# A change to a kernel

A Trainium2 kernel in Tile for eight cores. Each change is traced through the code before it is run; then its result is given, and at the end why.

## The inputs

From the reference program:

~~~python
D_MODEL = 1024
BATCH = 1
SEQ = 1024
DEPTH = 2
CHUNK = 64
N_META = 16
N_MIXERS = 2
EPS = 1e-6
GLA_HEADS = 4
GLA_KEY = D_MODEL // 2
GLA_DK = GLA_KEY // GLA_HEADS
GLA_DV = D_MODEL // GLA_HEADS
GLA_GATE_RANK = 16
GLA_TAU = 16.0
GLA_IN = 2 * GLA_KEY + 2 * D_MODEL
ATT_HEADS = 8
ATT_HEAD_DIM = D_MODEL // ATT_HEADS
KV_LATENT = 256
IDX_HEADS = 8
IDX_DIM = 64
TOPK_MAX = 256
Q_BLOCK = 128
DSA_IN = ATT_HEADS * ATT_HEAD_DIM + KV_LATENT + IDX_HEADS * IDX_DIM + IDX_DIM + IDX_HEADS
REL_BUCKETS = 32
REL_MAX_DIST = 128
D_FF = -(-(8 * D_MODEL) // (3 * 256)) * 256
N_GLA = (DEPTH + 1) // 2
N_DSA = DEPTH // 2
kernel_name = "hybrid_gla_dsa_streaming_trunk"
_drawn_inputs = setup_float32
def setup_float32(seed: int = 0) -> dict:
    key = jax.random.key(0)
    ks = jax.random.split(key, 20)
    nrm = lambda k, shape, fan_in: jax.random.normal(k, shape, jnp.float32) * fan_in ** -0.5
    gain = lambda k, shape: 1.0 + 0.05 * jax.random.normal(k, shape, jnp.float32)
    return {
        "x": jax.random.normal(ks[0], (BATCH, SEQ, D_MODEL), jnp.float32),
        "meta": jax.random.normal(ks[1], (N_META, D_MODEL), jnp.float32),
        "norm_mix": gain(ks[2], (DEPTH, D_MODEL)),
        "norm_ffn": gain(ks[3], (DEPTH, D_MODEL)),
        "norm_final": gain(ks[4], (D_MODEL,)),
        "gla_w_in": nrm(ks[5], (N_GLA, D_MODEL, GLA_IN), D_MODEL),
        "gla_w_a1": nrm(ks[6], (N_GLA, D_MODEL, GLA_GATE_RANK), D_MODEL),
        "gla_w_a2": nrm(ks[7], (N_GLA, GLA_GATE_RANK, GLA_KEY), GLA_GATE_RANK),
        "gla_b_a": 0.1 * jax.random.normal(ks[8], (N_GLA, GLA_KEY), jnp.float32),
        "gla_g_out": gain(ks[9], (N_GLA, D_MODEL)),
        "gla_w_out": nrm(ks[10], (N_GLA, D_MODEL, D_MODEL), D_MODEL),
        "dsa_w_in": nrm(ks[11], (N_DSA, D_MODEL, DSA_IN), D_MODEL),
        "dsa_g_kv": gain(ks[12], (N_DSA, KV_LATENT)),
        "dsa_w_uk": nrm(ks[13], (N_DSA, ATT_HEADS, KV_LATENT, ATT_HEAD_DIM), KV_LATENT),
        "dsa_w_uv": nrm(ks[14], (N_DSA, ATT_HEADS, KV_LATENT, ATT_HEAD_DIM), KV_LATENT),
        "dsa_w_out": nrm(ks[15], (N_DSA, ATT_HEADS * ATT_HEAD_DIM, D_MODEL), ATT_HEADS * ATT_HEAD_DIM),
        "rel_bias": 0.5 * jax.random.normal(ks[16], (REL_BUCKETS, ATT_HEADS), jnp.float32),
        "ffn_w_in": nrm(ks[17], (DEPTH, D_MODEL, 2 * D_FF), D_MODEL),
        "ffn_w_out": nrm(ks[18], (DEPTH, D_FF, D_MODEL), D_FF),
    }
def setup_float32(seed=0):
    import zlib
    import numpy as np
    out = dict(_drawn_inputs(seed))
    spreads = {}
    factors = {'dsa_g_kv': 6.639}
    for name, (base, spread) in spreads.items():
        noise = np.random.default_rng([zlib.crc32(name.encode()), seed]).standard_normal(out[name].shape)
        drawn = base * np.exp(spread * noise) if base else spread * noise
        out[name] = __import__('jax').numpy.asarray(drawn.astype(out[name].dtype))
    for name, factor in factors.items():
        out[name] = (out[name] * factor).astype(out[name].dtype)
    return out
def setup_inputs():
    return {k: jnp.asarray(v).astype(jnp.bfloat16) for k, v in setup_float32(0).items()}
~~~

## The kernel

This version passes the check below. Parts that the changes do not touch are left out, as marked.

~~~python
import ml_dtypes
import numpy as np
import concourse.bass as bass
import concourse.tile as tile
from concourse import mybir
F32 = mybir.dt.float32
F32R = mybir.dt.float32r
BF = mybir.dt.bfloat16
F16 = mybir.dt.float16
AF = mybir.ActivationFunctionType
ALU = mybir.AluOpType
AX = mybir.AxisListType
D = 1024
FF = 2816
EPS = 1e-6
NR = 12
BIG = 1.0e30
GROUPS = [list(range(8))]
LNEXP = "natural_log_exp_and_others"
# ... lines 20 to 36 left out
def _constants():
    p = np.arange(128)
    ident = np.eye(128, dtype=np.float32)
# ... lines 40 to 54 left out
def kernel(tc, ins, outs):
    nc = tc.nc
    V, S, G, T, Y = nc.vector, nc.scalar, nc.gpsimd, nc.tensor, nc.sync
    pack, per, kcv, oh = _constants()
    pack_d = nc.inline_tensor(pack, "c_pack")
    per_d = nc.inline_tensor(per, "c_per")
    kc_d = nc.inline_tensor(kcv, "c_kc")
    oh_d = nc.inline_tensor(oh, "c_oh")
    pid = Y.partition_id()
    hd = pid // 2
    half = pid % 2
    vhd = V.partition_id() // 2
    gpid = G.partition_id()
    x, meta = ins["x"], ins["meta"]
    out = outs[0]
    import contextlib
    with contextlib.ExitStack() as top:
        cst = top.enter_context(tc.sbuf_pool(name="cst", bufs=1))
        ffp = top.enter_context(tc.sbuf_pool(name="ffp", bufs=4))
        wk = top.enter_context(tc.sbuf_pool(name="wk", bufs=1))
        dram = top.enter_context(tc.tile_pool(name="dram", bufs=1, space=bass.MemoryType.DRAM))
        def ctile(shape, dt, name):
            return cst.tile(shape, dt, name=name)
        S.preload_act_table_set(LNEXP)
        cp = ctile([128, 386], F32, "cp")
        ident, umat, jmat, ind = cp[:, 0:128], cp[:, 128:256], cp[:, 256:384], cp[:, 384:386]
        percore = ctile([128, 4], F32, "percore")
        qch, is_a, is_b = percore[:, 0:1], percore[:, 1:2], percore[:, 2:3]
        identb = ctile([128, 128], BF, "identb")
        identh = ctile([128, 128], F16, "identh")
        jb = ctile([128, 128], BF, "jb")
        onesf = ctile([128, 128], F32, "onesf")
# ... lines 87 to 131 stand in the diff
            Y.dma_start(out=xo[64:128, :], in_=x[0, bass.ds(pid * 64 + 512, 64), :])
            Y.dma_start(out=mo[:], in_=meta[bass.ds(pid * 2, 2), :])
            wgo = cst.tile([128, 8, D], BF, name="wgo", tag="wo")
            Y.dma_start(out=wgo[:], in_=ins["gla_w_out"][0].rearrange("(k p) c -> p k c", p=128))
# ... lines 136 to 220 stand in the diff
            dec = pa.tile([128, 8], F32, name="dec")
            S.activation(dec[:], totp[:], AF.Exp, scale=1.0 / 16.0)
            cum = pa.tile([128, 8], F32, name="cum")
# ... lines 224 to 329 stand in the diff
                    comb[:].rearrange("p s a e w -> p s (a e w)"),
                    remote_sem=cc.sems[0],
# ... lines 332 to 344 stand in the diff
        wd = pw2.tile([128, 8, 1864], BF, name="wd")
        src = ins["dsa_w_in"][0].rearrange("(k p) c -> p k c", p=128)
        wkd = pw2.tile([128, 8, 128], BF, name="wkd")
        uk = pw2.tile([128, 8, 2, 128], BF, name="uk")
        ohs = pw2.tile([32, 2080], BF, name="ohs")
# ... lines 350 to 353 left out
        bias = pw1.tile([128, 8, 1040], BF, name="bias")
        ukT = pw1.tile([128, 8, 2, 128], BF, name="ukT")
        tabd = dram.tile([8, 2080], BF, name="tabd")
        def load_dsa():
            for r in range(2):
                Y.dma_start(out=wkd[:, :, r * 64 : r * 64 + 64], in_=src[:, :, 1792:1856])
            Y.dma_start(out=wd[:, :, 1280:1864], in_=src[:, :, 1280:1864])
            Y.dma_start(out=wd[:, :, 0:1280], in_=src[:, :, 0:1280])
            Y.dma_start(out=uk[:], in_=ins["dsa_w_uk"][0].rearrange("h (e p) d -> p h e d", p=128))
            Y.dma_start(out=uv[:], in_=ins["dsa_w_uv"][0].rearrange("h (e p) d -> p h e d", p=128))
            Y.dma_start(out=kc[:], in_=kc_d[0:1, :].to_broadcast([128, 1040]))
        with tc.psum_pool(name="psB", bufs=1) as ps:
            acc = ps.tile([128, 3, 512], F32, name="accB")
            rv = ogr[:].rearrange("p r (a e w) -> p r a e w", a=2, e=2)
# ... lines 368 to 378 left out
            for b in range(3):
                n = 3 if b < 2 else 2
                V.tensor_tensor(
# ... lines 382 to 384 left out
                    ALU.add,
                )
        def norm_T(pool, ps, ps_tag, src, gcol, ntok, precise, hi_out, lo_out, tg):
            big = dict(tag="rl", bufs=2) if tg == "d" else {}
            sq = pool.tile([128, 8, ntok], F32R, name="sq" + tg, **big)
            hg = pool.tile([128, 8, ntok], F32, name="hg" + tg, **big)
            S.activation(sq[:, 0:4, :], src[:, 0:4, :], AF.Square)
            V.tensor_tensor(sq[:, 4:8, :], src[:, 4:8, :], src[:, 4:8, :], ALU.mult)
            for k2 in range(4):
                G.tensor_tensor(
                    hg[:, 2 * k2 : 2 * k2 + 2, :],
                    src[:, 2 * k2 : 2 * k2 + 2, :],
                    gT[:, gcol + 2 * k2 : gcol + 2 * k2 + 2].unsqueeze(2).to_broadcast([128, 2, ntok]),
                    ALU.mult,
                )
            sp = ps.tile([128, ntok], F32, name="sp" + tg, tag=ps_tag, bufs=2 if ps_tag == "pj" else 1)
# ... lines 401 to 412 stand in the diff
                if precise:
                    V.tensor_tensor(hg[:, sl, :], hg[:, sl, :], yb, ALU.mult)
                    S.copy(hi_out[:, sl, :], hg[:, sl, :])
                    V.tensor_tensor(lo_out[:, sl, :], hg[:, sl, :], hi_out[:, sl, :], ALU.subtract)
                else:
                    V.tensor_tensor(hi_out[:, sl, :], hg[:, sl, :], yb, ALU.mult)
        def ffn_load(i, j):
            w = ffp.tile([128, 8, 2, 256], BF, name="fw", tag="fw")
            src = ins["ffn_w_in"][i].rearrange("(k p) c -> p k c", p=128)
            Y.dma_start(out=w[:, :, 0, :], in_=src[:, :, j * 256 : (j + 1) * 256])
            Y.dma_start(out=w[:, :, 1, :], in_=src[:, :, FF + j * 256 : FF + (j + 1) * 256])
            w2 = ffp.tile([128, 2, D], BF, name="fw2", tag="fw2")
            Y.dma_start(
                out=w2[:], in_=ins["ffn_w_out"][i, j * 256 : (j + 1) * 256, :].rearrange("(a p) c -> p a c", p=128)
# ... lines 427 to 433 left out
        G.dma_start(out=ohs[:], in_=oh_d[:, :])
        G.dma_start(out=rb[:], in_=ins["rel_bias"][:, :])
        with tc.sbuf_pool(name="pc", bufs=1) as pc, tc.sbuf_pool(name="pc2", bufs=3) as pc2, tc.psum_pool(
            name="psC", bufs=1
        ) as ps:
            hh = pc.tile([128, 8, 132], F16, name="hhc")
            hl = pc.tile([128, 8, 132], BF, name="hlc")
# ... lines 441 to 472 left out
            for h in range(8):
                for e in range(2):
                    tp = ps.tile([128, 128], BF, name="tpu", tag="sp")
                    T.transpose(tp[:], uk[:, h, e, :], identb[:])
                    V.tensor_copy(ukT[:, h, e, :], tp[:])
            pend = []
            for j in range(11):
                w = fl[j][0]
                gu = [ps.tile([128, 2, 132], F32, name=f"gu{s}", tag=f"gu{s}", bufs=2) for s in range(2)]
                for s in range(2):
                    for a in range(2):
                        for i, src in enumerate((hh, hl)):
                            for ko in range(8):
                                T.matmul(
                                    gu[s][:, a, :],
                                    w[:, ko, s, a * 128 : (a + 1) * 128],
                                    src[:, ko, :],
# ... lines 490 to 493 left out
                S.activation(sg[:], gu[0][:], AF.Silu)
                V.tensor_tensor(sg[:], sg[:], gu[1][:], ALU.mult)
                ahi = pc2.tile([128, 2, 132], BF, name="ahi", tag="ahi")
                alo = pc2.tile([128, 2, 132], BF, name="alo", tag="alo")
                S.copy(ahi[:], sg[:])
                V.tensor_tensor(alo[:], sg[:], ahi[:], ALU.subtract)
# ... lines 500 to 506 stand in the diff
                V.tensor_tensor(
                    hT2[:, 3 * b : 3 * b + n, :],
                    hT2[:, 3 * b : 3 * b + n, :],
                    acc[:, b, 0 : n * 132].rearrange("p (a w) -> p a w", a=n),
                    ALU.add,
                )
        oT = wk.tile([128, 8, 128], F16, name="oT")
        wdo = cst.tile([128, 8, D], BF, name="wdo", tag="wo")
        Y.dma_start(out=wdo[:], in_=ins["dsa_w_out"][0].rearrange("(k p) c -> p k c", p=128))
        with contextlib.ExitStack() as st:
            pd = st.enter_context(tc.sbuf_pool(name="pd", bufs=1))
            hh = pd.tile([128, 8, 132], F16, name="hhd")
            hl = pd.tile([128, 8, 132], BF, name="hld")
            hv = [t[:].rearrange("p k (a b) -> p k a b", a=2)[:, :, :, 0:64] for t in (hh, hl)]
            kall = pd.tile([128, 8, 264], BF, name="kall")
            call = pd.tile([128, 8, 264], F16, name="call")
            qlat = pd.tile([128, 2, 8, 128], F16, name="qlat")
            crow = pd.tile([128, 9, 256], F16, name="crow")
            sc = pd.tile([128, 1040], F32, name="sc")
            negm = pd.tile([128, 1040], F32, name="negm")
            with tc.psum_pool(name="psD", bufs=1) as ps:
                norm_T(pd, ps, "pj", hT2, 8, 132, True, hh, hl, "d")
# ... lines 529 to 533 left out
                S.copy(ks[:, 0, :], kp[:])
                V.tensor_tensor(ks[:, 1, :], kp[:], ks[:, 0, :], ALU.subtract)
                with tc.collective(replica_groups=GROUPS, shared_outs=[kall[:]], sems=1) as cc:
                    inc = cc.remote_dma_broadcast_einops(
                        kall[:], ks[:].rearrange("p a w -> p (a w)"), remote_sem=cc.sems[0], repeat="R p f -> S p R f"
                    )
                    cc.wait_inc(cc.sems[0], inc, acquire=[kall[:]])
                cpz = ps.tile([128, 2, 132], F32, name="cpz", tag="pj", bufs=2)
                for e in range(2):
                    for ko in range(8):
                        T.matmul(
                            cpz[:, e, :],
                            wd[:, ko, 1024 + e * 128 : 1152 + e * 128],
                            hh[:, ko, :],
                            start=ko == 0,
                            stop=ko == 7,
                        )
                csq = pd.tile([128, 2, 132], F32R, name="csq")
                S.activation(csq[:], cpz[:], AF.Square)
                cps = ps.tile([128, 132], F32, name="cps", tag="pj", bufs=2)
# ... lines 554 to 561 stand in the diff
                        cs[:, e, :], cpz[:, e, :], gT[:, 34 + e : 35 + e], cy[:], ALU.mult, ALU.mult
                    )
                with tc.collective(replica_groups=GROUPS, shared_outs=[call[:]], sems=1) as cc:
                    inc = cc.remote_dma_broadcast_einops(
                        call[:], cs[:].rearrange("p a w -> p (a w)"), remote_sem=cc.sems[0], repeat="R p f -> S p R f"
                    )
                    cc.wait_inc(cc.sems[0], inc, acquire=[call[:]])
                qi = pd.tile([128, 2, 4, 128], BF, name="qi")
                for j in range(4):
                    qp = ps.tile([128, 2, 64], F32, name="qpi", tag="pj", bufs=2)
                    for ko in range(8):
                        for i in range(2):
                            T.matmul(
                                qp[:],
# ... lines 576 to 580 left out
                    qpf = qp[:].rearrange("p a b -> p (a b)")
                    S.copy(qi[:, 0, j, :], qpf)
                    V.tensor_tensor(qi[:, 1, j, :], qpf, qi[:, 0, j, :], ALU.subtract)
# ... lines 584 to 622 left out
                for h in range(8):
                    qp = ps.tile([128, 2, 64], F32, name="qpa", tag="pj", bufs=2)
# ... lines 625 to 629 left out
                for h in range(8):
                    qp = ps.tile([128, 2, 128], F32, name="qpl", tag="pj", bufs=2)
# ... lines 632 to 635 left out
                pl = st.enter_context(tc.sbuf_pool(name="pl", bufs=1, side="right", reuse_waits="tile"))
# ... lines 637 to 701 left out
                for kt in range(8):
                    tp = ps.tile([128, 256], F16, name="tpc", tag="pj", bufs=2)
# ... lines 704 to 706 left out
                tp = ps.tile([128, 256], F16, name="tpc", tag="pj", bufs=2)
# ... lines 708 to 751 left out
        with contextlib.ExitStack() as st:
            pg = st.enter_context(tc.sbuf_pool(name="pg", bufs=1))
            pg2 = st.enter_context(tc.sbuf_pool(name="pg2", bufs=3))
            ps = st.enter_context(tc.psum_pool(name="psG", bufs=1))
            gnf = pg.tile([128, D], BF, name="gnf")
            Y.dma_start(out=gnf[:], in_=ins["norm_final"][:].unsqueeze(0).to_broadcast([128, D]))
            for b in range(2):
# ... lines 759 to 769 left out
                V.tensor_tensor(
                    h3[:, 4 * b : 4 * b + 4, :].rearrange("p k (a w) -> p k a w", a=2),
                    hT[:, 4 * b : 4 * b + 4, :, 0:64],
                    ap[:].rearrange("p k (a w) -> p k a w", a=2),
                    ALU.add,
                )
            hh = pg.tile([128, 8, 128], F16, name="hhg")
            norm_T(pg, ps, "sp", h3, 24, 128, False, hh, None, "g")
            hrow = pg.tile([128, D], F32, name="hrow")
            for b in range(2):
                tr = ps.tile([128, 512], F32, name="tr", tag="sp")
                for k in range(4):
                    T.transpose(tr[:, k * 128 : (k + 1) * 128], h3[:, 4 * b + k, :], ident)
                V.tensor_copy(hrow[:, b * 512 : (b + 1) * 512], tr[:])
            acc = ps.tile([128, 2, 512], F32, name="accG")
# ... lines 785 to 796 left out
            for j in range(11):
                w = fl2[j][0]
                gu = [ps.tile([128, 2, 128], F32, name=f"gv{s}", tag=f"gu{s}", bufs=2) for s in range(2)]
                for s in range(2):
                    for a in range(2):
                        for ko in range(8):
                            T.matmul(
                                gu[s][:, a, :],
                                w[:, ko, s, a * 128 : (a + 1) * 128],
                                hh[:, ko, :],
# ... lines 807 to 809 left out
                sg = pg2.tile([128, 2, 128], F32, name="sgg", tag="sgg")
                S.activation(sg[:], gu[0][:], AF.Silu)
                act = pg2.tile([128, 2, 128], BF, name="act", tag="act")
                V.tensor_tensor(act[:], sg[:], gu[1][:], ALU.mult)
# ... lines 814 to 828 stand in the diff
            with tc.collective(replica_groups=GROUPS, shared_outs=[oall[:]], sems=1) as cc:
                inc = cc.remote_dma_broadcast_einops(oall[:], ob[:], remote_sem=cc.sems[0], repeat="R p f -> S p R f")
                cc.wait_inc(cc.sems[0], inc, acquire=[oall[:]])
            for b in range(2):
                Y.dma_start(
# ... lines 834 to 836 left out
~~~

## The check

Each version is built for the chip and then run in the instruction-level simulator with its race detector on. The run must end, and the outputs must be finite and agree with the reference within bounds. A version can fail by a data race, a semaphore race, a deadlock, NaN or inf, wrong values, a read of memory that it has not written, or a refusal by the build. The simulator fills memory that was never written with NaN and refuses most reads of bytes that still belong to an earlier tile. Tile gives a tile its slot at its first write; tiles of one tag take their slots in the order in which the code first writes them, while other ready work may be reordered; a deadlock over slots is found when the kernel is built. The race detector takes semaphore waits and drains, with what follows from them, as order. Queue order serves between TensorE's matmuls and transposes, except in the row-tile case below; on another engine it does not order a compute instruction's write after an earlier compute instruction's read, whatever the distance. It also counts as data races, when nothing orders them, two engines on one PSUM bank and 32-partition quadrant, reads included; two matmuls from different row tiles of one tiling mode into one bank and quadrant; and two Pool instructions in which different Q7 cores both read or both write the same 16 partitions, the cores being counted from each operand's start partition. A wait on an engine's compute instruction covers its earlier compute instructions. Most reads of SBUF or PSUM bytes last written under another tensor's name are refused, padding included.

## Change 1, to the kernel above

~~~diff
--- before.py
+++ after.py
@@ -87,45 +87,43 @@
         onesr = ctile([128, 128], F32R, "onesr")
         V.memset(onesf[:], 1.0)
         V.tensor_copy(onesr[:], onesf[:])
-        epsc = ctile([128, 1], F32, "epsc")
-        V.memset(epsc[:], EPS)
         gT = ctile([128, 36], F32, "gT")
         hT = wk.tile([128, 8, 2, 66], F32, name="hT")
-        def newton(pool, y, m, shape, eng, tg):
-            t = pool.tile(shape, F32, name="nt" + tg)
-            eng.tensor_tensor(t[:], y, y, ALU.mult)
-            eng.tensor_tensor(t[:], t[:], m, ALU.mult)
-            eng.tensor_scalar(t[:], t[:], -0.5, 1.5, ALU.mult, ALU.add)
-            eng.tensor_tensor(y, y, t[:], ALU.mult)
         with contextlib.ExitStack() as st:
             pa = st.enter_context(tc.sbuf_pool(name="pa", bufs=1))
-            pa2 = st.enter_context(tc.sbuf_pool(name="pa2", bufs=3))
+            pa2 = st.enter_context(tc.sbuf_pool(name="pa2", bufs=2))
             ps = st.enter_context(tc.psum_pool(name="psA", bufs=1))
             xr = pa.tile([128, 4, D], BF, name="xr")
             mr = pa.tile([16, D], BF, name="mr")
             for t in range(4):
                 Y.dma_start(out=xr[:, t, :], in_=x[0, bass.ds(half * 512 + t * 128, 128), :])
-            Y.dma_start(out=mr[:], in_=meta[:, :])
             S.dma_start(out=cp[:], in_=pack_d[:, :])
             gv = pa.tile([36, 128], BF, name="gv")
             S.dma_start(out=gv[0:16, :], in_=ins["norm_mix"].rearrange("a (k p) -> (a k) p", p=128))
             S.dma_start(out=gv[16:32, :], in_=ins["norm_ffn"].rearrange("a (k p) -> (a k) p", p=128))
             S.dma_start(out=gv[32:34, :], in_=ins["gla_g_out"].rearrange("a (k p) -> (a k) p", p=128))
             S.dma_start(out=gv[34:36, :], in_=ins["dsa_g_kv"].rearrange("a (k p) -> (a k) p", p=128))
+            S.dma_start(out=mr[:], in_=meta[:, :])
             w3 = ins["gla_w_in"][0].rearrange("(k p) c -> p k c", p=128)
-            wkv = pa.tile([128, 8, 384], BF, name="wkv")
-            Y.dma_start(out=wkv[:, :, 0:128], in_=w3[:, :, bass.ds(hd * 128 + 512, 128)])
-            Y.dma_start(out=wkv[:, :, 128:384], in_=w3[:, :, bass.ds(hd * 256 + 1024, 256)])
-            wa1 = pa.tile([128, 8, 16], BF, name="wa1")
-            Y.dma_start(out=wa1[:], in_=ins["gla_w_a1"][0].rearrange("(k p) c -> p k c", p=128))
+            wkv = pa.tile([128, 8, 400], BF, name="wkv")
+            for b in range(2):
+                sl = slice(4 * b, 4 * b + 4)
+                Y.dma_start(out=wkv[:, sl, 0:128], in_=w3[:, sl, bass.ds(hd * 128 + 512, 128)])
+                Y.dma_start(out=wkv[:, sl, 128:384], in_=w3[:, sl, bass.ds(hd * 256 + 1024, 256)])
+                if b == 0:
+                    S.dma_start(
+                        out=wkv[:, :, 384:400], in_=ins["gla_w_a1"][0].rearrange("(k p) c -> p k c", p=128)
+                    )
             wa2 = pa.tile([17, 128], F32, name="wa2")
             G.dma_start(out=wa2[0:16, :], in_=ins["gla_w_a2"][0])
             G.dma_start(out=wa2[16:17, :], in_=ins["gla_b_a"][:, :])
             wq = pa.tile([128, 8, 128], BF, name="wq")
             wr = pa.tile([128, 8, 256], BF, name="wr")
             Y.dma_start(out=wq[:], in_=w3[:, :, bass.ds(hd * 128, 128)])
+            Y.dma_start(out=percore[:], in_=per_d[bass.ds(pid, 1), :, :].rearrange("a p c -> (a p) c"))
             Y.dma_start(out=wr[:], in_=w3[:, :, bass.ds(hd * 256 + 2048, 256)])
-            Y.dma_start(out=percore[:], in_=per_d[bass.ds(pid, 1), :, :].rearrange("a p c -> (a p) c"))
+            gob = pa.tile([128, 256], BF, name="gob")
+            Y.dma_start(out=gob[:], in_=ins["gla_g_out"][0:1, :].to_broadcast([128, 256]))
             xo = pa.tile([128, D], BF, name="xo")
             mo = pa.tile([2, D], BF, name="mo")
             Y.dma_start(out=xo[0:64, :], in_=x[0, bass.ds(pid * 64, 64), :])
@@ -136,85 +134,107 @@
             V.tensor_copy(identb[:], ident)
             V.tensor_copy(identh[:], ident)
             V.tensor_copy(jb[:], jmat)
+            st.enter_context(tc.manual_schedule(engines={mybir.EngineType.PE, mybir.EngineType.Activation}))
             gps = ps.tile([128, 36], BF, name="gps", tag="m", bufs=2)
             T.transpose(gps[:], gv[:], identb[0:36, 0:36])
             V.tensor_copy(gT[:], gps[:])
+            hh = pa.tile([128, 8, 528], BF, name="hh")
+            hl = pa.tile([128, 8, 528], BF, name="hl")
+            kvp = ps.tile([128, 4, 512], F32, name="kvp", tag="kv")
+            def kv_mm(ko):
+                for src in (hh, hl):
+                    for t in range(4):
+                        T.matmul(
+                            kvp[:, t, 0:400],
+                            src[:, ko, t * 128 : (t + 1) * 128],
+                            wkv[:, ko, :],
+                            start=ko == 0 and src is hh,
+                            stop=ko == 7 and src is hl,
+                        )
+            for ko in range(8):
+                tp = ps.tile([128, 528], BF, name="tp", tag="a", bufs=2)
+                for t in range(4):
+                    T.transpose(tp[:, t * 128 : (t + 1) * 128], xr[:, t, ko * 128 : (ko + 1) * 128], identb[:])
+                T.transpose(tp[:, 512:528], mr[:, ko * 128 : (ko + 1) * 128], identb[0:16, 0:16])
+                S.activation(hh[:, ko, :], tp[:], AF.Copy, scale=gT[:, ko : ko + 1])
+                V.scalar_tensor_tensor(hl[:, ko, :], tp[:], gT[:, ko : ko + 1], hh[:, ko, :], ALU.mult, ALU.subtract)
+                if ko > 1:
+                    kv_mm(ko - 2)
+            kv_mm(6)
+            kv_mm(7)
             ss = pa.tile([128, 5], F32, name="ss")
             V.memset(ss[:], 1.0)
             for t in range(4):
-                junk = pa2.tile([128, D], F32, name="junk", tag="junk", bufs=2)
+                junk = pa2.tile([128, D], F32, name="junk", tag="junk")
                 S.activation(junk[:], xr[:, t, :], AF.Square, accum_out=ss[:, t : t + 1])
-            junk = pa2.tile([128, D], F32, name="junk", tag="junk", bufs=2)
+            junk = pa2.tile([128, D], F32, name="junk", tag="junk")
             S.activation(junk[0:16, :], mr[:], AF.Square, accum_out=ss[0:16, 4:5])
             ms = pa.tile([128, 5], F32, name="ms")
+            rs = pa.tile([128, 5], F32, name="rs")
+            rs2 = pa.tile([128, 5], F32, name="rs2")
+            rs2n = pa.tile([128, 5], F32, name="rs2n")
             V.tensor_scalar(ms[:], ss[:], 1.0 / D, EPS, ALU.mult, ALU.add)
-            rs = pa.tile([128, 5], F32, name="rs")
-            lnm = pa.tile([128, 5], F32, name="lnm")
-            S.activation(lnm[:], ms[:], AF.Ln)
-            S.activation(rs[:], lnm[:], AF.Exp, scale=-0.5)
-            newton(pa, rs[:], ms[:], [128, 5], V, "a")
-            rB = pa.tile([128, 528], F32, name="rB")
-            rps = ps.tile([128, 512], F32, name="rps", tag="m", bufs=2)
+            G.tensor_scalar(rs[:], ms[:], -0.5, None, ALU.pow)
+            V.tensor_tensor(rs2[:], rs[:], rs[:], ALU.mult)
+            V.tensor_scalar(rs2n[:], rs2[:], 1.0 / 256.0, None, ALU.mult)
+            def q_mm(qp, kos, c0, c1):
+                for ko in kos:
+                    for src in (hh, hl):
+                        T.matmul(
+                            qp,
+                            wq[:, ko, :],
+                            src[:, ko, c0:c1],
+                            start=ko == 0 and src is hh,
+                            stop=ko == 7 and src is hl,
+                        )
+            qp = ps.tile([128, 512], F32, name="qp", tag="m", bufs=2)
+            q_mm(qp[:], range(4), 0, 512)
+            t1r = pa.tile([128, 4, 16], F32, name="t1r")
+            V.tensor_tensor(
+                t1r[:], kvp[:, :, 384:400], rs[:, 0:4].unsqueeze(2).to_broadcast([128, 4, 16]), ALU.mult
+            )
+            t1 = pa.tile([17, 528], F32, name="t1")
+            V.memset(t1[:], 1.0)
+            t1p = ps.tile([16, 512], F32, name="t1p", tag="m", bufs=2)
             for t in range(4):
-                dg = pa2.tile([128, 128], F32, name="dg", tag="dg", bufs=2)
-                V.tensor_scalar(dg[:], ident, rs[:, t : t + 1], None, ALU.mult)
-                T.matmul(rps[:, t * 128 : (t + 1) * 128], onesf[:], dg[:], start=True, stop=True)
-            V.tensor_copy(rB[:, 0:512], rps[:])
-            rps2 = ps.tile([128, 16], F32, name="rps2", tag="m", bufs=2)
-            dg = pa2.tile([128, 128], F32, name="dg", tag="dg", bufs=2)
-            V.tensor_scalar(dg[0:16, 0:16], ident[0:16, 0:16], rs[0:16, 4:5], None, ALU.mult)
-            T.matmul(rps2[:], onesf[0:16, :], dg[0:16, 0:16], start=True, stop=True)
-            V.tensor_copy(rB[:, 512:528], rps2[:])
-            hh = pa.tile([128, 8, 528], F16, name="hh")
-            hl = pa.tile([128, 8, 528], BF, name="hl")
-            kvp = ps.tile([128, 4, 512], F32, name="kvp", tag="kv")
-            t1p = ps.tile([16, 512], F32, name="t1p", tag="m", bufs=2)
-            for ko in range(8):
-                tp = ps.tile([128, 528], BF, name="tp", tag="t", bufs=2)
-                for t in range(4):
-                    T.transpose(tp[:, t * 128 : (t + 1) * 128], xr[:, t, ko * 128 : (ko + 1) * 128], identb[:])
-                T.transpose(tp[:, 512:528], mr[:, ko * 128 : (ko + 1) * 128], identb[0:16, 0:16])
-                val = pa2.tile([128, 528], F32, name="val", tag="val")
-                V.scalar_tensor_tensor(val[:], tp[:], gT[:, ko : ko + 1], rB[:], ALU.mult, ALU.mult)
-                S.copy(hh[:, ko, :], val[:])
-                G.tensor_tensor(hl[:, ko, :], val[:], hh[:, ko, :], ALU.subtract)
+                T.transpose(t1p[:, t * 128 : (t + 1) * 128], t1r[:, t, :], ident)
+            V.tensor_copy(t1[0:16, 0:512], t1p[:])
+            vsb = pa.tile([128, 4, 256], F32, name="vsb")
+            q_mm(qp[:], range(4, 8), 0, 512)
+            zp = ps.tile([128, 512], F32, name="zp", tag="a", bufs=2)
+            for t in range(4):
+                T.matmul(zp[:, t * 128 : (t + 1) * 128], t1[:, t * 128 : (t + 1) * 128], wa2[:], start=True, stop=True)
+            kvm = ps.tile([16, 400], F32, name="kvm", tag="m", bufs=2)
             for ko in range(8):
                 for src in (hh, hl):
-                    first, last = ko == 0 and src is hh, ko == 7 and src is hl
-                    T.matmul(t1p[:], wa1[:, ko, :], src[:, ko, 0:512], start=first, stop=last)
-                    for t in range(4):
-                        T.matmul(
-                            kvp[:, t, 0:384], src[:, ko, t * 128 : (t + 1) * 128], wkv[:, ko, :], start=first, stop=last
-                        )
-            def kin(outp, lhs, rhs):
-                for ko in range(8):
-                    for i, src in enumerate((hh, hl)):
-                        T.matmul(outp, lhs(src, ko), rhs(src, ko), start=ko == 0 and i == 0, stop=ko == 7 and i == 1)
-            t1 = pa.tile([17, 528], F32, name="t1")
-            V.memset(t1[:], 1.0)
-            V.tensor_copy(t1[0:16, 0:512], t1p[:])
-            t1m = ps.tile([16, 16], F32, name="t1m", tag="m", bufs=2)
-            kin(t1m[:], lambda s, k: wa1[:, k, :], lambda s, k: s[:, k, 512:528])
-            V.tensor_copy(t1[0:16, 512:528], t1m[:])
-            vsb = pa.tile([128, 4, 256], F32, name="vsb")
-            S.copy(vsb[:], kvp[:, :, 128:384])
-            def log_sig(dst, zp, shape, tg):
-                na = pa.tile(shape, F32, name="na" + tg)
-                S.activation(na[:], zp, AF.Abs)
-                S.activation(na[:], na[:], AF.Exp, scale=-1.0)
-                S.activation(na[:], na[:], AF.Ln, bias=1.0)
-                V.scalar_tensor_tensor(dst, zp, 0.0, na[:], ALU.min, ALU.subtract)
-            zp = ps.tile([128, 512], F32, name="zp", tag="m", bufs=2)
-            for t in range(4):
-                T.matmul(zp[:, t * 128 : (t + 1) * 128], t1[:, t * 128 : (t + 1) * 128], wa2[:], start=True, stop=True)
+                    T.matmul(
+                        kvm[:], src[:, ko, 512:528], wkv[:, ko, :], start=ko == 0 and src is hh, stop=ko == 7 and src is hl
+                    )
             gsb = pa.tile([128, 512], F32, name="gsb")
-            log_sig(gsb[:], zp[:], [128, 512], "x")
-            rcp = ps.tile([128, 512], F32, name="rcp", tag="m", bufs=2)
-            T.matmul(rcp[:], umat, gsb[:], start=True, stop=True)
+            na = pa.tile([128, 512], F32, name="na")
+            rcp = ps.tile([128, 512], F32, name="rcp", tag="a", bufs=2)
             ee = pa.tile([128, 4, 128], F32, name="ee")
-            S.activation(ee[:].rearrange("p a b -> p (a b)"), rcp[:], AF.Exp, scale=1.0 / 16.0)
             kd = pa.tile([128, 4, 128], F32, name="kd")
-            V.tensor_tensor(kd[:], ee[:], kvp[:, :, 0:128], ALU.mult)
+            H = [slice(0, 256), slice(256, 512)]
+            for b in range(2):
+                V.tensor_scalar(na[:, H[b]], zp[:, H[b]], 0.0, None, ALU.max)
+                V.scalar_tensor_tensor(na[:, H[b]], zp[:, H[b]], 0.0, na[:, H[b]], ALU.min, ALU.subtract)
+                S.activation(na[:, H[b]], na[:, H[b]], AF.Exp)
+            for b in range(2):
+                S.activation(na[:, H[b]], na[:, H[b]], AF.Ln, bias=1.0)
+                V.scalar_tensor_tensor(gsb[:, H[b]], zp[:, H[b]], 0.0, na[:, H[b]], ALU.min, ALU.subtract)
+                T.matmul(rcp[:, H[b]], umat, gsb[:, H[b]], start=True, stop=True)
+            qT = pa.tile([128, 528], F32, name="qT")
+            for b in range(2):
+                S.activation(
+                    ee[:, 2 * b : 2 * b + 2, :].rearrange("p a b -> p (a b)"), rcp[:, H[b]], AF.Exp, scale=1.0 / 16.0
+                )
+                V.tensor_tensor(
+                    kd[:, 2 * b : 2 * b + 2, :], ee[:, 2 * b : 2 * b + 2, :], kvp[:, 2 * b : 2 * b + 2, 0:128], ALU.mult
+                )
+                for t in (2 * b, 2 * b + 1):
+                    S.activation(vsb[:, t, :], kvp[:, t, 128:384], AF.Copy, scale=rs2[:, t : t + 1])
+            V.tensor_scalar(qT[:, 0:512], qp[:], 128.0**-0.5, None, ALU.mult)
             totp = ps.tile([128, 8], F32, name="totp", tag="m", bufs=2)
             for t in range(4):
                 T.matmul(totp[:, 2 * t : 2 * t + 2], gsb[:, t * 128 : (t + 1) * 128], ind, start=True, stop=True)
@@ -224,106 +244,131 @@
             V.tensor_copy(cum[:, 0:1], dec[:, 0:1])
             for c in range(1, 8):
                 V.tensor_tensor(cum[:, c : c + 1], cum[:, c - 1 : c], dec[:, c : c + 1], ALU.mult)
-            kvm = ps.tile([16, 384], F32, name="kvm", tag="m", bufs=2)
-            kin(kvm[:], lambda s, k: s[:, k, 512:528], lambda s, k: wkv[:, k, :])
-            vm = pa.tile([16, 384], F32, name="vm")
-            S.copy(vm[:], kvm[:])
+            kvc = ps.tile([128, 8, 256], F32, name="kvc", tag="kv")
+            loc = pa.tile([128, 8, 256], F32, name="loc")
+            sfin = pa.tile([128, 257], F32, name="sfin")
+            for c in range(8):
+                p0 = (c % 2) * 64
+                T.matmul(kvc[:, c, :], kd[p0 : p0 + 64, c // 2, :], vsb[p0 : p0 + 64, c // 2, :], start=True, stop=True)
+                if c == 0:
+                    V.tensor_copy(loc[:, 0, :], kvc[:, 0, :])
+                else:
+                    V.scalar_tensor_tensor(
+                        loc[:, c, :], loc[:, c - 1, :], dec[:, c : c + 1], kvc[:, c, :], ALU.mult, ALU.add
+                    )
+            V.tensor_copy(sfin[:, 256:257], cum[:, 7:8])
+            V.scalar_tensor_tensor(sfin[:, 0:256], loc[:, 6, :], dec[:, 7:8], kvc[:, 7, :], ALU.mult, ALU.add)
+            sall = pa.tile([128, 8, 257], F32, name="sall")
+            with tc.collective(replica_groups=GROUPS, shared_outs=[sall[:]], sems=1) as cc:
+                inc = cc.remote_dma_broadcast_einops(sall[:], sfin[:], remote_sem=cc.sems[0], repeat="R p f -> S p R f")
+                cc.wait_inc(cc.sems[0], inc, acquire=[sall[:]])
+            vm = pa.tile([16, 400], F32, name="vm")
+            V.tensor_scalar(vm[:, 0:128], kvm[:, 0:128], rs2[0:16, 4:5], None, ALU.mult)
+            V.tensor_copy(vm[:, 128:384], kvm[:, 128:384])
+            V.tensor_scalar(vm[:, 384:400], kvm[:, 384:400], rs[0:16, 4:5], None, ALU.mult)
+            t1m = ps.tile([16, 16], F32, name="t1m", tag="m", bufs=2)
+            T.transpose(t1m[:], vm[:, 384:400], ident[0:16, 0:16])
+            V.tensor_copy(t1[0:16, 512:528], t1m[:])
+            qpm = ps.tile([128, 16], F32, name="qpm", tag="m", bufs=2)
+            q_mm(qpm[:], range(8), 512, 528)
+            V.tensor_scalar(qT[:, 512:528], qpm[:], 128.0**-0.5, None, ALU.mult)
             zm = ps.tile([16, 128], F32, name="zm", tag="m", bufs=2)
             T.matmul(zm[:], t1[:, 512:528], wa2[:], start=True, stop=True)
+            nm = pa.tile([16, 128], F32, name="nm")
             gm = pa.tile([16, 128], F32, name="gm")
-            log_sig(gm[:], zm[:], [16, 128], "m")
+            V.tensor_scalar(nm[:], zm[:], 0.0, None, ALU.max)
+            V.scalar_tensor_tensor(nm[:], zm[:], 0.0, nm[:], ALU.min, ALU.subtract)
+            S.activation(nm[:], nm[:], AF.Exp)
+            S.activation(nm[:], nm[:], AF.Ln, bias=1.0)
+            V.scalar_tensor_tensor(gm[:], zm[:], 0.0, nm[:], ALU.min, ALU.subtract)
+            srg = pa.tile([128, 5, 256], F32, name="srg")
+            def r_mm(o, c0, c1):
+                for ko in range(8):
+                    for src in (hh, hl):
+                        T.matmul(
+                            o, src[:, ko, c0:c1], wr[:, ko, :], start=ko == 0 and src is hh, stop=ko == 7 and src is hl
+                        )
+            rp = [ps.tile([128, 2, 256], F32, name=f"rp{e}", tag="a", bufs=2) for e in range(2)]
+            r_mm(rp[0][:, 0, :], 0, 128)
             rcm = ps.tile([16, 128], F32, name="rcm", tag="m", bufs=2)
             T.matmul(rcm[:], umat[0:16, 0:16], gm[:], start=True, stop=True)
             kdm = pa.tile([16, 128], F32, name="kdm")
             S.activation(kdm[:], rcm[:], AF.Exp, scale=1.0 / 16.0)
             V.tensor_tensor(kdm[:], kdm[:], vm[:, 0:128], ALU.mult)
+            r_mm(rp[0][:, 1, :], 128, 256)
             smp = ps.tile([128, 256], F32, name="smp", tag="m", bufs=2)
             T.matmul(smp[:], kdm[:], vm[:, 128:384], start=True, stop=True)
             smeta = pa.tile([128, 256], F32, name="smeta")
             V.tensor_copy(smeta[:], smp[:])
-            sinit = pa.tile([128, 256], F32, name="sinit")
-            V.tensor_scalar(sinit[:], smeta[:], is_a, None, ALU.mult)
-            kvc = ps.tile([128, 8, 256], F32, name="kvc", tag="kv")
-            loc = pa.tile([128, 8, 256], F32, name="loc")
-            for c in range(8):
-                p0 = (c % 2) * 64
-                T.matmul(kvc[:, c, :], kd[p0 : p0 + 64, c // 2, :], vsb[p0 : p0 + 64, c // 2, :], start=True, stop=True)
-                prev = sinit[:] if c == 0 else loc[:, c - 1, :]
-                V.scalar_tensor_tensor(loc[:, c, :], prev, dec[:, c : c + 1], kvc[:, c, :], ALU.mult, ALU.add)
-            sall = pa.tile([128, 8, 256], F32, name="sall")
-            sfin = pa.tile([128, 256], F32, name="sfin")
-            V.tensor_copy(sfin[:], loc[:, 7, :])
-            with tc.collective(replica_groups=GROUPS, shared_outs=[sall[:]], sems=1) as cc:
-                inc = cc.remote_dma_broadcast_einops(sall[:], sfin[:], remote_sem=cc.sems[0], repeat="R p f -> S p R f")
-                cc.wait_inc(cc.sems[0], inc, acquire=[sall[:]])
-            rp = [ps.tile([128, 512], F32, name=f"rp{e}", tag="t", bufs=2) for e in range(2)]
-            qp = ps.tile([128, 512], F32, name="qp", tag="m", bufs=2)
-            qT = pa.tile([128, 528], F32, name="qT")
-            srg = pa.tile([128, 2, 528], F32, name="srg")
-            kin(qp[:], lambda s, k: wq[:, k, :], lambda s, k: s[:, k, 0:512])
-            V.tensor_scalar(qT[:, 0:512], qp[:], 128.0**-0.5, None, ALU.mult)
-            for e in range(2):
-                kin(rp[e][:], lambda s, k: wr[:, k, e * 128 : (e + 1) * 128], lambda s, k: s[:, k, 0:512])
-                S.activation(srg[:, e, 0:512], rp[e][:], AF.Silu)
-            mp = ps.tile([128, 3, 16], F32, name="mp", tag="m", bufs=2)
-            kin(mp[:, 0, :], lambda s, k: wq[:, k, :], lambda s, k: s[:, k, 512:528])
-            for e in range(2):
-                kin(mp[:, 1 + e, :], lambda s, k: wr[:, k, e * 128 : (e + 1) * 128], lambda s, k: s[:, k, 512:528])
-            V.tensor_scalar(qT[:, 512:528], mp[:, 0, :], 128.0**-0.5, None, ALU.mult)
-            S.activation(srg[:, :, 512:528], mp[:, 1:3, :], AF.Silu)
-            for e in range(2):
-                V.tensor_scalar(srg[:, e, :], srg[:, e, :], gT[:, 32 + e : 33 + e], None, ALU.mult)
+            for t in range(2, 4):
+                r_mm(rp[1][:, t - 2, :], t * 128, t * 128 + 128)
+            rm = ps.tile([16, 256], F32, name="rm", tag="m", bufs=2)
+            r_mm(rm[:], 512, 528)
+            for t in range(4):
+                S.activation(srg[:, t, :], rp[t // 2][:, t % 2, :], AF.Silu, scale=rs[:, t : t + 1])
+                G.tensor_tensor(srg[:, t, :], srg[:, t, :], gob[:], ALU.mult)
+            S.activation(srg[0:16, 4, :], rm[:], AF.Silu, scale=rs[0:16, 4:5])
+            G.tensor_tensor(srg[0:16, 4, :], srg[0:16, 4, :], gob[0:16, :], ALU.mult)
+            mine = sall[:, bass.ds(vhd * 2, 1), :].rearrange("p a f -> p (a f)")
+            cb = pa.tile([128, 1], F32, name="cb")
             sin = pa.tile([128, 256], F32, name="sin")
-            V.tensor_scalar(
-                sin[:], sall[:, bass.ds(vhd * 2, 1), :].rearrange("p a f -> p (a f)"), is_b, None, ALU.mult
-            )
-            op = ps.tile([128, 4, 512], F32, name="op", tag="kv")
-            for c in range(8):
-                V.scalar_tensor_tensor(loc[:, c, :], sin[:], cum[:, c : c + 1], loc[:, c, :], ALU.mult, ALU.add)
-                for e in range(2):
+            V.scalar_tensor_tensor(cb[:], mine[:, 256:257], is_b, is_a, ALU.mult, ALU.add)
+            V.tensor_scalar(sin[:], smeta[:], cb[:], None, ALU.mult)
+            V.scalar_tensor_tensor(sin[:], mine[:, 0:256], is_b, sin[:], ALU.mult, ALU.add)
+            comb = pa.tile([128, 8, 2, 2, 66], F16, name="comb")
+            oss = pa.tile([128, 5], F32, name="oss")
+            ojk = pa.tile([128, 256], F32, name="ojk")
+            oy = pa.tile([128, 5], F32, name="oy")
+            op = ps.tile([128, 8, 256], F32, name="op", tag="kv")
+            def head_norm(t, n):
+                S.activation(ojk[0:n, :], op[0:n, t, :], AF.Square, accum_out=oss[0:n, t : t + 1])
+                V.tensor_scalar(oy[0:n, t : t + 1], oss[0:n, t : t + 1], rs2n[0:n, t : t + 1], EPS, ALU.mult, ALU.add)
+                G.tensor_scalar(oy[0:n, t : t + 1], oy[0:n, t : t + 1], -0.5, rs[0:n, t : t + 1], ALU.pow, ALU.mult)
+                f = pa2.tile([128, 256], F32, name="ogf", tag="ogf")
+                hl2 = pa2.tile([128, 2, 256], F16, name="ogh", tag="ogh")
+                V.scalar_tensor_tensor(f[0:n, :], op[0:n, t, :], oy[0:n, t : t + 1], srg[0:n, t, :], ALU.mult, ALU.mult)
+                S.copy(hl2[0:n, 0, :], f[0:n, :])
+                V.tensor_tensor(hl2[0:n, 1, :], f[0:n, :], hl2[0:n, 0, :], ALU.subtract)
+                return hl2
+            def flip(t, n, hl2):
+                tpc = ps.tile([128, 4, 128], F16, name="tpc", tag="m", bufs=2)
+                for a in range(2):
+                    for e in range(2):
+                        T.transpose(
+                            tpc[:, a * 2 + e, 0:n], hl2[0:n, a, e * 128 : (e + 1) * 128], identh[0:n, 0:n]
+                        )
+                s0, s1, w0, w = (2 * t, 2 * t + 2, 0, 64) if n == 128 else (0, 8, 64, 2)
+                V.tensor_copy(
+                    comb[:, s0:s1, :, :, w0 : w0 + w].rearrange("p s a e w -> p (a e) s w"),
+                    tpc[:, :, 0:n].rearrange("p q (s w) -> p q s w", w=w),
+                )
+            for k2 in range(4):
+                tp = ps.tile([128, 2, 132], BF, name="tpo", tag="m", bufs=2)
+                for k in range(2):
+                    ko = 2 * k2 + k
+                    T.transpose(tp[:, k, 0:128], xo[:, ko * 128 : (ko + 1) * 128], identb[:])
+                    T.transpose(tp[:, k, 128:130], mo[:, ko * 128 : (ko + 1) * 128], identb[0:2, 0:2])
+                V.tensor_copy(
+                    hT[:, 2 * k2 : 2 * k2 + 2, :, 0:64], tp[:, :, 0:128].rearrange("p k (a b) -> p k a b", a=2)
+                )
+                for a in range(2):
+                    V.tensor_copy(hT[:, 2 * k2 : 2 * k2 + 2, a, 64:66], tp[:, :, 128:130])
+            T.matmul(op[0:16, 4, :], qT[:, 512:528], smeta[:], start=True, stop=True)
+            hm = head_norm(4, 16)
+            flip(4, 16, hm)
+            prev = None
+            for t in range(4):
+                for c in (2 * t, 2 * t + 1):
+                    V.scalar_tensor_tensor(loc[:, c, :], sin[:], cum[:, c : c + 1], loc[:, c, :], ALU.mult, ALU.add)
+                    p0 = (c % 2) * 64
                     T.matmul(
-                        op[:, e, c * 64 : (c + 1) * 64],
-                        loc[:, c, e * 128 : (e + 1) * 128],
-                        qT[:, c * 64 : (c + 1) * 64],
-                        start=True,
-                        stop=True,
-                    )
-            for e in range(2):
-                T.matmul(
-                    op[:, 2, e * 16 : e * 16 + 16],
-                    smeta[:, e * 128 : (e + 1) * 128],
-                    qT[:, 512:528],
-                    start=True,
-                    stop=True,
-                )
-            osq = pa.tile([128, 2, 528], F32R, name="osq")
-            S.activation(osq[:, :, 0:512], op[:, 0:2, :], AF.Square)
-            S.activation(osq[:, :, 512:528], op[:, 2, 0:32].rearrange("p (e m) -> p e m", e=2), AF.Square)
-            S.preload_act_table_set(LNEXP)
-            ssp = ps.tile([128, 512], F32, name="ssp", tag="m", bufs=2)
-            ssm = ps.tile([128, 16], F32, name="ssm", tag="m", bufs=2)
-            for e in range(2):
-                T.matmul(ssp[:], onesr[:], osq[:, e, 0:512], start=e == 0, stop=e == 1)
-            for e in range(2):
-                T.matmul(ssm[:], onesr[:], osq[:, e, 512:528], start=e == 0, stop=e == 1)
-            om = pa.tile([128, 528], F32, name="om")
-            ol = pa.tile([128, 528], F32, name="ol")
-            V.tensor_scalar(om[:, 0:512], ssp[:], 1.0 / 256.0, EPS, ALU.mult, ALU.add)
-            V.tensor_scalar(om[:, 512:528], ssm[:], 1.0 / 256.0, EPS, ALU.mult, ALU.add)
-            S.activation(ol[:], om[:], AF.Ln)
-            S.activation(ol[:], ol[:], AF.Exp, scale=-0.5)
-            newton(pa, ol[:], om[:], [128, 528], V, "o")
-            comb = pa.tile([128, 8, 2, 2, 66], BF, name="comb")
-            og = pa.tile([128, 2, 528], F32, name="og")
-            for e in range(2):
-                V.tensor_tensor(srg[:, e, :], srg[:, e, :], ol[:], ALU.mult)
-                V.tensor_tensor(og[:, e, 0:512], srg[:, e, 0:512], op[:, e, :], ALU.mult)
-                V.tensor_tensor(og[:, e, 512:528], srg[:, e, 512:528], op[:, 2, e * 16 : e * 16 + 16], ALU.mult)
-                for c0, c1, o0, w in ((0, 512, 0, 64), (512, 528, 64, 2)):
-                    src = og[:, e, c0:c1].rearrange("p (s w) -> p s w", s=8)
-                    S.copy(comb[:, :, 0, e, o0 : o0 + w], src)
-                    V.tensor_tensor(comb[:, :, 1, e, o0 : o0 + w], src, comb[:, :, 0, e, o0 : o0 + w], ALU.subtract)
-            ogr = wk.tile([128, 8, 264], BF, name="ogr")
+                        op[p0 : p0 + 64, t, :], qT[:, c * 64 : (c + 1) * 64], loc[:, c, :], start=True, stop=True
+                    )
+                if prev is not None:
+                    flip(t - 1, 128, prev)
+                prev = head_norm(t, 128)
+            flip(3, 128, prev)
+            ogr = wk.tile([128, 8, 264], F16, name="ogr")
             with tc.collective(replica_groups=GROUPS, shared_outs=[ogr[:]], sems=1) as cc:
                 inc = cc.remote_dma_broadcast_einops(
                     ogr[:],
@@ -332,13 +377,6 @@
                     rearrange="R p S c -> S p R c",
                 )
                 cc.wait_inc(cc.sems[0], inc, acquire=[ogr[:]])
-            for ko in range(8):
-                tp = ps.tile([128, 132], BF, name="tpo", tag="t", bufs=2)
-                T.transpose(tp[:, 0:128], xo[:, ko * 128 : (ko + 1) * 128], identb[:])
-                T.transpose(tp[:, 128:130], mo[:, ko * 128 : (ko + 1) * 128], identb[0:2, 0:2])
-                V.tensor_copy(hT[:, ko, :, 0:64], tp[:, 0:128].rearrange("p (a b) -> p a b", a=2))
-                V.tensor_copy(hT[:, ko, 0, 64:66], tp[:, 128:130])
-                V.tensor_copy(hT[:, ko, 1, 64:66], tp[:, 128:130])
         hT2 = hT[:].rearrange("p k a b -> p k (a b)")
         pw1 = top.enter_context(tc.sbuf_pool(name="pw1", bufs=1))
         pw2 = tc.alloc_tile_pool(name="pw2", bufs=1, side="right")
@@ -401,12 +439,8 @@
             for k in range(8):
                 T.matmul(sp[:], onesr[:], sq[:, k, :], start=k == 0, stop=k == 7)
             y = pool.tile([128, ntok], F32, name="y" + tg)
-            S.activation(y[:], sp[:], AF.Ln, bias=epsc[:, 0:1], scale=1.0 / D)
-            S.activation(y[:], y[:], AF.Exp, scale=-0.5)
-            if precise:
-                m = pool.tile([128, ntok], F32, name="m" + tg)
-                V.tensor_scalar(m[:], sp[:], 1.0 / D, EPS, ALU.mult, ALU.add)
-                newton(pool, y[:], m[:], [128, ntok], V, tg)
+            V.tensor_scalar(y[:], sp[:], 1.0 / D, EPS, ALU.mult, ALU.add)
+            G.tensor_scalar(y[:], y[:], -0.5, None, ALU.pow)
             yb = y[:].unsqueeze(1).to_broadcast([128, 2, ntok])
             for k2 in range(4):
                 sl = slice(2 * k2, 2 * k2 + 2)
@@ -500,7 +534,6 @@
                 pend.append((j, ahi, alo))
                 if len(pend) > 1:
                     down(*pend.pop(0))
-            S.preload_act_table_set(LNEXP)
             down(*pend.pop(0))
             for b in range(3):
                 n = 3 if b < 2 else 2
@@ -554,8 +587,8 @@
                 for e in range(2):
                     T.matmul(cps[:], onesr[:], csq[:, e, :], start=e == 0, stop=e == 1)
                 cy = pd.tile([128, 132], F32, name="cy")
-                S.activation(cy[:], cps[:], AF.Ln, bias=epsc[:, 0:1], scale=1.0 / 256.0)
-                S.activation(cy[:], cy[:], AF.Exp, scale=-0.5)
+                V.tensor_scalar(cy[:], cps[:], 1.0 / 256.0, EPS, ALU.mult, ALU.add)
+                G.tensor_scalar(cy[:], cy[:], -0.5, None, ALU.pow)
                 cs = pd.tile([128, 2, 132], F16, name="cs")
                 for e in range(2):
                     V.scalar_tensor_tensor(
@@ -814,15 +847,14 @@
                 pend.append((j, act))
                 if len(pend) > 1:
                     down2(*pend.pop(0))
-            S.preload_act_table_set(LNEXP)
             down2(*pend.pop(0))
             V.tensor_tensor(hrow[:], hrow[:], acc[:].rearrange("p a b -> p (a b)"), ALU.add)
             fsq = pg.tile([128, D], F32, name="fsq")
             fs = pg.tile([128, 1], F32, name="fs")
             S.activation(fsq[:], hrow[:], AF.Square, accum_out=fs[:])
             fy = pg.tile([128, 1], F32, name="fy")
-            S.activation(fy[:], fs[:], AF.Ln, bias=epsc[:, 0:1], scale=1.0 / D)
-            S.activation(fy[:], fy[:], AF.Exp, scale=-0.5)
+            V.tensor_scalar(fy[:], fs[:], 1.0 / D, EPS, ALU.mult, ALU.add)
+            G.tensor_scalar(fy[:], fy[:], -0.5, None, ALU.pow)
             ob = pg.tile([128, D], BF, name="ob")
             V.scalar_tensor_tensor(ob[:], hrow[:], fy[:], gnf[:], ALU.mult, ALU.mult)
             oall = pg.tile([128, 8, D], BF, name="oall")
~~~

### Trace

1. Inventory, in the diff's order.
 - Setup: `epsc` and `newton` are dropped; `pa2` goes to bufs=2; `mr` is loaded on the S queue; `wkv` widens to 400 columns and absorbs `wa1`; `gob` is new.
 - Projection: a `manual_schedule` of PE and Activation is entered. `hh`/`hl` hold x·g without the rms factor; `rs` comes from `G ... ALU.pow`; `rs2` and `rs2n` are new; `log_sig` is inlined in halves. PSUM tags are `kv` (1), `a` (2), `m` (2).
 - State: `sfin`/`sall` widen to 257 columns; the meta state moves into `cb`/`sin`. `r`, `op` and the head norm become token-major, with `flip` transposing back; `comb`/`ogr` become F16; the `tpo` block moves earlier.
 - Tail: `norm_T`, `cy` and `fy` use pow; two table preloads go.

2. Input widths. `gob` takes `ins["gla_g_out"][0:1, :].to_broadcast([128, 256])`, while the printed setup has 1024 columns. The untouched line `gv[32:34, :]` puts the same tensor in 2 rows of 128, which is 256 values, and `wa2[16:17, :]` is 128 wide from `gla_b_a[:, :]`. The passing kernel therefore receives these already cut to a head's width, and 256 agrees with that.

3. PSUM space. `kvp` is 4·512·4 = 8192 bytes, 4 banks; `kvc` and `op` are 8·256·4 = 8192, also 4. `tp` is 1056 bytes, one bank, and `rp` is 2048, one bank. The total is 4 + 2 + 2 = 8 banks. In SBUF, `val`, `rB`, `dg`, `osq`, `om`, `ol` and `og` leave, more than `srg`, `gob`, `ojk` and the `ogf`/`ogh` pairs add.

4. Can the fixed PE order deadlock on tag `m`? First writes run gps, qp, t1p, kvm, totp, t1m, qpm, zm, rcm, smp, rm, four tpo, then five tpc.
 - t1p takes gps's slot, freed by the gT copy. qp stays open across t1p; kvm takes t1p's slot after `V.tensor_copy(t1[0:16, 0:512], t1p[:])`, whose inputs are earlier on PE.
 - totp needs qp read by the qT scaling; the second `q_mm(qp[:], range(4, 8), ...)` precedes totp on PE.
 - t1m and qpm follow the reads of kvm and totp. zm needs t1m copied, rcm needs qpm read, smp needs `gm` done, rm needs the `kdm` Exp.
 - tpo follows the smeta copy and the Silu of rm. Of the PE and ACT work, each release depends only on what is written earlier, so no cycle closes.

5. Tags `a` and `kv`. tp(0) and tp(1) fill both slots; tp(2) waits for hh/hl of 0, then `kv_mm(0)` follows; tp(7) waits for 5. zp and rcp replace the last two tp, and rp[0] waits for the `gsb` reads of zp. rp[1] waits for both `ee` Exps, which precede `kdm`'s Exp on ACT. kvc waits for the t1r, kd and vsb reads of kvp, all earlier; op waits for kvc's reads by `loc` and `sfin`. No cycle appears here either.

6. Do accumulation groups clear each other? The Trainium skill page on PSUM says a first matmul clears the written bits of the whole bank over the quadrants it writes. kvp[:, t, 0:400] owns bank t. qp stays open, but t1p is in another bank. rp[0][:, 0, :] finishes its 16 matmuls before rp[0][:, 1, :] starts in that bank, and the data survives. kvm is alone in its slot. The op writes are single matmuls, so no partial sum is lost.

7. Row tiles in kvc. c=0 uses kd partitions 0–63 and c=1 uses 64–127, both writing bank 0. Between them comes `V.tensor_copy(loc[:, 0, :], kvc[:, 0, :])`; Tile serialises two engines on one bank of a tensor, so matmul 1 waits for that read, which waited for matmul 0. At c=7 the read of c=6 does the same. The op matmuls have K=128 and differ only in column tile, 0 or 64.

8. Reads sharing a bank. op t=0 and t=1 share bank 0, 2 and 3 share bank 1, and meta t=4 is in bank 2. ACT's Square reads op, then V reads it after `oy`, which depends on `oss`; matmuls for t=1 are ordered after both by the same bank rule. Likewise tp is read by ACT and then by V, because hl needs hh. The kvp reads by V (`kd`) and ACT (`vsb`) are ordered by the tracker.

9. Is the rms factor restored everywhere? k and v each lack one rs. `vsb` carries rs2, so kᵀv is right; t1r carries rs before the transpose. For meta, k gets rs2, v none and the gate columns rs. q lacks rs: `oy` = (rs²·sum/256 + EPS)^-0.5 · rs, exactly the norm of rs·o. The r branch has `scale=rs` inside Silu. The values agree.

10. Log-sigmoid: max(z,0), then min(z,0) minus it, gives −|z|; Exp, Ln with bias 1, then min(z,0) minus the log. This equals the removed `log_sig` without Abs, and the Exp argument is never positive.

11. Meta state. Half a: cb = is_a = 1, sin = smeta. Half b: cb = cum[7] of its partner, sin = smeta·cum + the partner's final state. Then loc gains sin·cum[c]; both match the old recurrence. `sfin` has columns 0:256 from loc[6], dec 7 and kvc 7, and column 256 from cum, so all 257 are written before the broadcast.

12. Partial tiles. t1's row 16 is one from the memset, and columns 512:528 are filled by t1m before zm. srg[:, 4] and `oss` column 4 are used only on 0:16. `ss` was set to 1 beforehand, so pow sees positive numbers on every partition. In comb, flip(4) writes 64:66 for all eight s, and t=0..3 write 0:64 for 2t and 2t+1; no gap is left. hT gets k pairs, columns 0:64 and 64:66 for both a.

13. Operand legality. V ops take one PSUM tensor each (`hl`: tp with hh; `loc`: loc with kvc). All G ops read SBUF only, starting at partition 0, so each Q7 core keeps its own 16 partitions. The transposes into `tpc` are F16 to F16 with even runs (128 or 16 columns), as paired 2-byte writes require. The skill's engine table allows ACT to read PSUM.

14. Buffers and names. hm's ogh is read by flip(4) before `head_norm(1)` reuses its slot; flip(0) precedes head_norm(2). `prev` is set before first use. `epsc` has no remaining printed use; the left-out lines cannot be checked. F16 comb against BF `wgo` lies in left-out lines, though F16 `hh` already meets BF weights in the printed matmuls.

15. Weighing. No printed line produces a failure. The riskiest new access is the token-major `op`, two tiles to a bank, written by PE while ACT and V read; the bank serialisation within one tensor closes it. The fixed PE/ACT order is second, closed by the release chain of step 4. The forecast is a pass, with the residual risk in unseen lines and the builder's treatment of the manual order.

Verdict before the run: it passes the check (chance of passing: 77 in 100).

### Result

The version was refused by the build.

~~~text
AssertionError: tensor_scalar on nc.gpsimd: op0=pow and op1=bypass must each be one of bypass, add, subtract, mult, max, min, is_equal, is_gt, is_ge, is_le, is_lt, the Pool engine's TENSOR_SCALAR op set (neuron-cc: NCC_IXCG966 "Instruction engine check failed (Pool)"; a bit-vector op pair is a Vector-engine-only form there, NCC_IBIR766). not_equal and the bit-vector ops run on nc.vector.tensor_scalar; divide, pow, mod and abs_max on neither engine's tensor_scalar
~~~

## Trying a fix

The message refuses a Pool `tensor_scalar` with op0=pow and op1=bypass. `G.tensor_scalar(rs[:], ms[:], -0.5, None, ALU.pow)` is the first such line written; it names no op1. The change brought it in for the Ln/Exp pair. The pow lines for `y`, `cy` and `fy` have the same form, and the one for `oy` pairs pow with mult. Step 13 checked the memory and partitions of these operands, not the op set. The message excludes pow on nc.vector too, so moving engines cannot help. A repair needs an inverse square root from allowed ops: ScalarE Ln, then Exp at scale -0.5. ScalarE's Exp is inexact, so `rs`, `oy` and the precise `y` also need the removed Newton step. All five places are mended.

~~~diff
--- before.py
+++ after.py
@@ -90,4 +90,10 @@
         gT = ctile([128, 36], F32, "gT")
         hT = wk.tile([128, 8, 2, 66], F32, name="hT")
+        def newton(pool, y, m, shape, eng, tg):
+            t = pool.tile(shape, F32, name="nt" + tg)
+            eng.tensor_tensor(t[:], y, y, ALU.mult)
+            eng.tensor_tensor(t[:], t[:], m, ALU.mult)
+            eng.tensor_scalar(t[:], t[:], -0.5, 1.5, ALU.mult, ALU.add)
+            eng.tensor_tensor(y, y, t[:], ALU.mult)
         with contextlib.ExitStack() as st:
             pa = st.enter_context(tc.sbuf_pool(name="pa", bufs=1))
@@ -175,5 +181,7 @@
             rs2n = pa.tile([128, 5], F32, name="rs2n")
             V.tensor_scalar(ms[:], ss[:], 1.0 / D, EPS, ALU.mult, ALU.add)
-            G.tensor_scalar(rs[:], ms[:], -0.5, None, ALU.pow)
+            S.activation(rs[:], ms[:], AF.Ln)
+            S.activation(rs[:], rs[:], AF.Exp, scale=-0.5)
+            newton(pa, rs[:], ms[:], [128, 5], V, "a")
             V.tensor_tensor(rs2[:], rs[:], rs[:], ALU.mult)
             V.tensor_scalar(rs2n[:], rs2[:], 1.0 / 256.0, None, ALU.mult)
@@ -320,9 +328,14 @@
             ojk = pa.tile([128, 256], F32, name="ojk")
             oy = pa.tile([128, 5], F32, name="oy")
+            om = pa.tile([128, 5], F32, name="om")
             op = ps.tile([128, 8, 256], F32, name="op", tag="kv")
             def head_norm(t, n):
                 S.activation(ojk[0:n, :], op[0:n, t, :], AF.Square, accum_out=oss[0:n, t : t + 1])
-                V.tensor_scalar(oy[0:n, t : t + 1], oss[0:n, t : t + 1], rs2n[0:n, t : t + 1], EPS, ALU.mult, ALU.add)
-                G.tensor_scalar(oy[0:n, t : t + 1], oy[0:n, t : t + 1], -0.5, rs[0:n, t : t + 1], ALU.pow, ALU.mult)
+                yc, mc = oy[0:n, t : t + 1], om[0:n, t : t + 1]
+                V.tensor_scalar(mc, oss[0:n, t : t + 1], rs2n[0:n, t : t + 1], EPS, ALU.mult, ALU.add)
+                S.activation(yc, mc, AF.Ln)
+                S.activation(yc, yc, AF.Exp, scale=-0.5)
+                newton(pa, yc, mc, [n, 1], V, f"o{t}")
+                V.tensor_tensor(yc, yc, rs[0:n, t : t + 1], ALU.mult)
                 f = pa2.tile([128, 256], F32, name="ogf", tag="ogf")
                 hl2 = pa2.tile([128, 2, 256], F16, name="ogh", tag="ogh")
@@ -440,6 +453,10 @@
                 T.matmul(sp[:], onesr[:], sq[:, k, :], start=k == 0, stop=k == 7)
             y = pool.tile([128, ntok], F32, name="y" + tg)
-            V.tensor_scalar(y[:], sp[:], 1.0 / D, EPS, ALU.mult, ALU.add)
-            G.tensor_scalar(y[:], y[:], -0.5, None, ALU.pow)
+            m = pool.tile([128, ntok], F32, name="m" + tg) if precise else y
+            V.tensor_scalar(m[:], sp[:], 1.0 / D, EPS, ALU.mult, ALU.add)
+            S.activation(y[:], m[:], AF.Ln)
+            S.activation(y[:], y[:], AF.Exp, scale=-0.5)
+            if precise:
+                newton(pool, y[:], m[:], [128, ntok], V, tg)
             yb = y[:].unsqueeze(1).to_broadcast([128, 2, ntok])
             for k2 in range(4):
@@ -535,4 +552,5 @@
                 if len(pend) > 1:
                     down(*pend.pop(0))
+            S.preload_act_table_set(LNEXP)
             down(*pend.pop(0))
             for b in range(3):
@@ -589,5 +607,6 @@
                 cy = pd.tile([128, 132], F32, name="cy")
                 V.tensor_scalar(cy[:], cps[:], 1.0 / 256.0, EPS, ALU.mult, ALU.add)
-                G.tensor_scalar(cy[:], cy[:], -0.5, None, ALU.pow)
+                S.activation(cy[:], cy[:], AF.Ln)
+                S.activation(cy[:], cy[:], AF.Exp, scale=-0.5)
                 cs = pd.tile([128, 2, 132], F16, name="cs")
                 for e in range(2):
@@ -848,4 +867,5 @@
                 if len(pend) > 1:
                     down2(*pend.pop(0))
+            S.preload_act_table_set(LNEXP)
             down2(*pend.pop(0))
             V.tensor_tensor(hrow[:], hrow[:], acc[:].rearrange("p a b -> p (a b)"), ALU.add)
@@ -855,5 +875,6 @@
             fy = pg.tile([128, 1], F32, name="fy")
             V.tensor_scalar(fy[:], fs[:], 1.0 / D, EPS, ALU.mult, ALU.add)
-            G.tensor_scalar(fy[:], fy[:], -0.5, None, ALU.pow)
+            S.activation(fy[:], fy[:], AF.Ln)
+            S.activation(fy[:], fy[:], AF.Exp, scale=-0.5)
             ob = pg.tile([128, D], BF, name="ob")
             V.scalar_tensor_tensor(ob[:], hrow[:], fy[:], gnf[:], ALU.mult, ALU.mult)
~~~

No pow is left in a printed line, and Ln, Exp and Newton are forms the passing kernel used. In `head_norm` the new Ln and Exp follow their Square in the fixed ACT order, so no cycle should appear. Added tiles are a few bytes wide, or return where they stood. EPS is already inside each argument, so `epsc` stays unnecessary. The refusal may have hidden a fault in the token-major state, the manual order or an unseen line; that is the main risk. Chance of passing: 72 in 100.

The patched version passed the check.

The run confirms that Ln, Exp and Newton on ScalarE and VectorE cure the refusal; the patched version was not run on a chip. The patch gives up the Pool power and puts the Ln and Exp of `rs` and `oy` into ACT's manual order. It also brings back `newton` and two of the three `S.preload_act_table_set(LNEXP)` lines that the change dropped; the one after the `osq` activations stays out. No run tested those apart, so their need is not proven. No printed `pow` remains; the left-out lines cannot be checked for one.

## Why change 1 failed

The rule is the builder's: each ALU op of a `tensor_scalar` must be in the op set of the engine that issues it. It is checked while the instruction is built, so operand shapes, values and order play no part. Before the change every printed inverse square root was an Ln and an Exp activation, with `newton` where precision was wanted, and no printed line used `pow`.

On a chip. The build refuses this version, so no program exists and nothing reaches a chip.

The trace in hindsight. Step 13 went wrong. It passed every Pool instruction with "All G ops read SBUF only, starting at partition 0", which tests memory and partitions only. Step 1 had listed that `rs` comes from `G ... ALU.pow`, and step 9 used the power in its algebra, but no step asked whether Pool's `tensor_scalar` has it.

The printed diff marked the place: five lines put on `nc.gpsimd` an op that no printed line of the earlier kernel uses, and they replace working Ln and Exp pairs. That gives the suspicion; the builder's rule decides it.

Step 15's "No printed line produces a failure" falls with step 13. The PSUM space of step 3 and the algebra of step 9 hold on recounting. The patched version keeps that layout and passed, and no run showed a second fault.

To carry over. When a change puts a computation on an engine's `tensor_scalar`, check each ALU op, op0 and op1, against that engine's own op set, besides its memory and partitions; by the builder's message `pow` belongs to the `tensor_scalar` of neither `nc.gpsimd` nor `nc.vector`.
